# A change to a kernel

A Trainium2 kernel in raw Bass. Each change is traced through the code before it is run; then its result is given, and at the end why.

## The inputs

From the reference program:

~~~python
D_MODEL = 1024
BATCH = 1
SEQ = 512
DEPTH = 1
DEC_BATCH = 1
DEC_SEQ = 64
PAST_LEN = 512
CHUNK = 64
N_META = 16
QBLOCK = 128
EPS = 1e-6
D_SSM = 2 * D_MODEL
SSM_HEAD_DIM = 64
SSM_HEADS = D_SSM // SSM_HEAD_DIM
SSM_GROUPS = 8
SSM_HPG = SSM_HEADS // SSM_GROUPS
D_STATE = 128
CONV_W = 4
D_CONV = D_SSM + 2 * SSM_GROUPS * D_STATE
ATTN_HEADS = 16
ATTN_HEAD_DIM = 64
D_ATTN = ATTN_HEADS * ATTN_HEAD_DIM
D_FF = 2816
OFF_XBC = D_SSM
OFF_DT = OFF_XBC + D_CONV
OFF_Q = OFF_DT + SSM_HEADS
OFF_K = OFF_Q + D_ATTN
OFF_V = OFF_K + D_ATTN
OFF_F = OFF_V + D_ATTN
OFF_GS = OFF_F + ATTN_HEADS
OFF_GA = OFF_GS + D_MODEL
D_IN_PROJ = OFF_GA + D_MODEL
kernel_name = 'fox_ssd_gated_hybrid_stream'
~~~

The reference program's inputs, by name, type and shape:

~~~text
x_prompt: float32 [1, 512, 1024]
x_sample: float32 [1, 64, 1024]
cache_k: float32 [1, 1, 512, 16, 64]
cache_v: float32 [1, 1, 512, 16, 64]
cache_logf: float32 [1, 1, 512, 16]
state_ssm: float32 [1, 1, 32, 64, 128]
state_conv: float32 [1, 1, 3, 4096]
meta_tokens: float32 [16, 1024]
norm_ffn1: float32 [1, 1024]
ffn1_w_in: float32 [1, 1024, 5632]
ffn1_w_out: float32 [1, 2816, 1024]
norm_mix: float32 [1, 1024]
w_in: float32 [1, 1024, 11312]
conv_w: float32 [1, 4, 4096]
conv_b: float32 [1, 4096]
dt_bias: float32 [1, 32]
a_log: float32 [1, 32]
d_skip: float32 [1, 32]
f_bias: float32 [1, 16]
ssm_norm: float32 [1, 2048]
w_br_ssm: float32 [1, 2048, 1024]
w_br_attn: float32 [1, 1024, 1024]
w_out: float32 [1, 1024, 1024]
norm_ffn2: float32 [1, 1024]
ffn2_w_in: float32 [1, 1024, 5632]
ffn2_w_out: float32 [1, 2816, 1024]
norm_final: float32 [1024]
~~~

## The kernel

This version passes the check below. Parts that the changes do not touch are left out, as marked.

~~~python
from contextlib import ExitStack, contextmanager
import concourse.bass as bass
from concourse import mybir
F32 = mybir.dt.float32
F32R = mybir.dt.float32r
BF16 = mybir.dt.bfloat16
ALU = mybir.AluOpType
ACT = mybir.ActivationFunctionType
AX = mybir.AxisListType
P = 128
D = 1024
SAMPLE = 64
META = 16
SEQ = 512
PROMPT = META + SEQ
TOK = SAMPLE + PROMPT
PAST = 512
KT = D // P
# ... lines 19 to 38 left out
TILES = 5
ROWS = [128, 128, 128, 128, TOK - 512]
HALF = TOK // 2
# ... lines 42 to 48 left out
CHUNKS = [(0, 64), (64, 128), (128, 256), (256, 384), (384, 512), (512, TOK)]
THIRDS = [(0, 8), (8, 8), (16, 6)]
KEPT = [(0, SAMPLE), (SAMPLE + META, TOK)]
DENSE = TOK - META
# ... lines 53 to 63 left out
def looped(eng, iters, counts, pers):
    base = [c.n for c in counts]
    with eng.Fori(0, iters) as i:
        for c, p in zip(counts, pers):
            c.i, c.per = i, p
        yield i
        moved = [c.n - b for c, b in zip(counts, base)]
        assert moved == list(pers), (moved, list(pers))
    for c, b, p in zip(counts, base, pers):
        c.i, c.per, c.n = None, 0, b + p * iters
class Stream:
# ... lines 75 to 80 left out
    def all(self):
        return [self.duo, *self.uses, self.out, self.act, self.dve]
PRIMED = 2
MID = ["z", "x", "bc", "z", "x", "bc", "v", "q0", "q1", "k"]
DUOS = len(MID)
# ... lines 86 to 88 left out
OUTS = {"z": TILES, "v": TILES, "x": 2, "bc": 2, "q0": 1, "q1": 1, "k": 2, "gate": 2}
MID_OUTS = sum(OUTS[k] for k in MID[:DUOS])
GATE_OUTS = 2 * GATE_DUOS
OUT_AT = [sum(OUTS[k] for k in MID[:n]) for n in range(len(MID))]
MID_PER = [10, 5, 5, MID_OUTS, MID_OUTS, 0]
JOBS = 4 * TILES
# ... lines 95 to 102 left out
QUARTERS = {1: [(0, 0), (0, 2), (0, 3), (0, 5)], 2: [(0, 2), (0, 5), (1, 0), (1, 2)], TILES: [(0, 2), (1, 2), (2, 2), (3, 2)]}
# ... lines 104 to 130 left out
    before = {6: [("rows", 1, 0)] * (g == 0)}
# ... lines 132 to 203 left out
def freed(i, n, t):
    return i * MID_OUTS + (KT + 1 + OUT_AT[n] + t + 1)
# ... lines 206 to 210 left out
    before = PAST if t == 0 else t * P - SAMPLE
    return before, before + ROWS[t]
def key_blocks(t):
    return TILES if t == 0 else t + 1
def fox_ssd_hybrid_kernel(nc, x_prompt, x_sample, cache_k, cache_v, cache_logf, state_ssm, state_conv,
# ... lines 216 to 221 left out
    with ctx:
        def sb(name, shape, dt=F32, scope=ctx):
            return scope.enter_context(nc.sbuf_tensor(name, shape, dt))
        def sem(name):
            return ctx.enter_context(nc.semaphore(name))
        h_spill = nc.dram_tensor("h_spill", [P, KT * TOK], F32).ap()
        oa_spill = nc.dram_tensor("oa_spill", [KT, P, TOK], F32).ap()
        os_spill = nc.dram_tensor("os_spill", [2 * KT, P, TOK], F32).ap()
        acs_rows = nc.dram_tensor("acs_rows", [SSM_HEADS, TOK], F32).ap()
# ... lines 231 to 235 left out
        xah = sb("xah", [P, KT, TOK], F32R)
        xal = sb("xal", [P, KT, TOK], F32R)
# ... lines 238 to 245 left out
        tokt = sb("tokt", [P, TILES, P])
        scanm = sb("scanm", [48, TOK])
# ... lines 248 to 250 left out
        passed, met = sem("passed"), sem("met")
# ... lines 252 to 265 left out
        with ExitStack() as s:
            F1 = ffn_buffers(s, "1", ("h", "rs", "full", "xbh", "xbl", "act", "ss"), TOK)
            xin = sb("xin", [P, TILES, D], F32, s)
            prow = sb("prow", [P, 3, P], F32, s)
        with ExitStack() as s:
            sb("t_behind_h", [P, KT + 3, TOK], F32, s)
            tcol = sb("tcol", [48, 8], F32, s)
            tx = sb("tx", [48, TOK], F32, s)
            tb = sb("tb", [48, TOK], F32, s)
            tsteps = sb("tsteps", [48, TOK], F32, s)
            tsum = sb("tsum", [48, TOK], F32, s)
            tdec = sb("tdec", [32, TOK], F32, s)
            tstack = sb("tstack", [P, TOK], F32, s)
# ... lines 279 to 283 left out
            lft = sb("lft", [P, TILES, 64], F32, s)
            one16 = sb("one16", [16, PAST], F32, s)
        with ExitStack() as s:
            qz = sb("qz", [P, 4, TOK], F32, s)
            kT = sb("kT", [P, 2, TOK], F32, s)
            vt = sb("vt", [P, TILES, 256], F32, s)
# ... lines 290 to 294 left out
            brow = sb("brow", [P, 4, TOK], F32, s)
            dec = sb("dec", [P, 4, TILES], F32, s)
# ... lines 297 to 299 left out
            zs = sb("zs", [P, 2, TILES, 256], F32, s)
            sraw = sb("sraw", [P, 2, P], F32, s)
            cv = sb("cv", [P, 4, TOK], F32, s)
            with ExitStack() as g:
# ... lines 304 to 312 left out
                yg = sb("yg", [P, TILES, 256], F32, g)
# ... lines 314 to 318 left out
                yT = sb("yT", [P, 2, TOK], F32, g)
                cst = yT[0:3, :, 0:512]
            with ExitStack() as g:
                bias = sb("bias", [P, 2, PAST + P + PROMPT], F32, g)
                p0 = sb("p0", [P, PAST + P], F32, g)
                pp = sb("pp", [P, 2, TOK], F32, g)
                pt = sb("pt", [P, 2, TILES * P], F32, g)
                kcr = pt[:, :, :].rearrange("p a b -> p (a b)")[:, 0:PAST * 2].rearrange("p (a c) -> p a c", a=4)
                otok = sb("otok", [P, TILES, 256], F32, g)
                ktok = sb("ktok", [P, TILES, 256], F32, g)
                oT = pp
                mx = sb("mx", [P, 4], F32, g)
                rsum = sb("rsum", [P, 4], F32, g)
                rinv = sb("rinv", [P, 4], F32, g)
        with ExitStack() as s:
            sb("x_behind_z", [P, 19516], F32, s)
            xuh = sb("xuh", [P, KT, TOK], F32R, s)
            xul = sb("xul", [P, KT, TOK], F32R, s)
        with ExitStack() as s:
            G2 = ffn_buffers(s, "2", ("xbh", "full", "act", "rs"), DENSE)
            gates = sb("gates", [P, 2 * KT, DENSE], F32, s)
            G2.update(ffn_buffers(s, "2", ("h", "xbl", "ss"), DENSE))
            ytok = gates[:, 0:9, :].rearrange("p a b -> p (a b)")[:, 0:TILES * D].rearrange(
                "p (t c) -> p t c", t=TILES)
        x_in = sem("x_in")
        par_in, consts, par_T, par_ready = sem("par_in"), sem("consts"), sem("par_T"), sem("par_ready")
        raw_ready = [sem("raw_ready0"), sem("raw_ready1")]
        hi_ready, split_done, key_split = sem("hi_ready"), sem("split_done"), sem("key_split")
        cleared = sem("cleared")
        lin_out, act_free, dve_free = sem("lin_out"), sem("act_free"), sem("dve_free")
        gated, full_ready, xhi_ready, x_ready = sem("gated"), sem("full_ready"), sem("xhi_ready"), sem("x_ready")
        sq_ready, sq_used, ss_ready, ss_summed = sem("sq_ready"), sem("sq_used"), sem("ss_ready"), sem("ss_summed")
# ... lines 351 to 357 stand in the diff
        z_used, hist_ready = sem("z_used"), sem("hist_ready")
        tap0_ready, taps_done, tanh_ready, cv_done = sem("tap0_ready"), sem("taps_done"), sem("tanh_ready"), sem("cv_done")
        brow_in, sraw_in, sraw_T, sini_ready = sem("brow_in"), sem("sraw_in"), sem("sraw_T"), sem("sini_ready")
        dec_ready, cst_T, cst_ready, cst_out = sem("dec_ready"), sem("cst_T"), sem("cst_ready"), sem("cst_out")
        xb_T, xb_ready, cb_ready, cbm_ready = sem("xb_T"), sem("xb_ready"), sem("cb_ready"), sem("cbm_ready")
        seg_ready, e_ready, m_ready, xd_ready = sem("seg_ready"), sem("e_ready"), sem("m_ready"), sem("xd_ready")
        st_ready, s_ready, yo_ready, yd_ready = sem("st_ready"), sem("s_ready"), sem("yo_ready"), sem("yd_ready")
        y_used, yg_ready, sq_done, rv_ready = sem("y_used"), sem("yg_ready"), sem("sq_done"), sem("rv_ready")
        rt_ready, yn_ready, yT_T, yT_ready, yT_out = (sem(n) for n in ("rt_ready", "yn_ready", "yT_T", "yT_ready", "yT_out"))
        st_sample = sem("st_sample")
        sf_T, sto_ready, sto_out = sem("sf_T"), sem("sto_ready"), sem("sto_out")
        kc_in, vc_in, kc_T, kc_ready = sem("kc_in"), sem("vc_in"), sem("kc_T"), sem("kc_ready")
        ktok_T, ktok_ready, k_out, v_out = sem("ktok_T"), sem("ktok_ready"), sem("k_out"), sem("v_out")
        bias_in = [sem("bias_in0"), sem("bias_in1")]
        qk_ready, s_free, p_ready, p_T = (sem(n) for n in ("qk_ready", "s_free", "p_ready", "p_T"))
        pt_ready, pv_ready, o_ready, pz_ready = sem("pt_ready"), sem("pv_ready"), sem("o_ready"), sem("pz_ready")
        o_T, oT_ready, oT_out = sem("o_T"), sem("oT_ready"), sem("oT_out")
        stage_in = [sem("stage_in0"), sem("stage_in1")]
        fin_T, fin_ready, y_out = sem("fin_T"), sem("fin_ready"), sem("y_out")
        def rows_of(w):
            return w[0].rearrange("(k p) n -> p k n", p=P)
        win1, wout1, winp = rows_of(ffn1_w_in), rows_of(ffn1_w_out), rows_of(w_in)
        win2, wout2 = rows_of(ffn2_w_in), rows_of(ffn2_w_out)
        wbs, wba, wo = rows_of(w_br_ssm), rows_of(w_br_attn), rows_of(w_out)
        def state_rows(s, g):
            return s[0, 0].rearrange("(g h) p n -> g (h p) n", h=4)[bass.ds(g, 1)].rearrange(
                "g (j q) n -> q (g j) n", q=P)
        def scores(t):
            before, n = score_span(t)
            return p0[:, 0:n] if t == 0 else pp[0:ROWS[t], t % 2, SAMPLE:SAMPLE + n]
        X_MIX = KT + FF // P + 2 * KT
        SPLITS_MIX = FF // P + 3 * 4 + 2
        block = ctx.enter_context(nc.Block())
        @block.sync
        def _(sp):
# ... lines 393 to 399 left out
            def r(slot, k0, k1, c0, c1):
                return raw[:, slot, k0:k1, c0:c1]
# ... lines 402 to 407 left out
            def ffn(win, wout, slots):
                for t0, nt in THIRDS:
                    with looped(sp, nt // 2, st.all(), [2, 1, 1, 0, 0, 0]) as i:
                        for n, s in enumerate(slots):
                            pair(s, win, i * 256 + (t0 + n) * P, FF)
                    with looped(sp, 2, st.all(), [2, 1, 1, 0, 0, 0]) as i:
# ... lines 414 to 456 left out
            def mid(now, steps):
                for step in flat(steps):
# ... lines 459 to 475 left out
                    elif kind == "cst":
                        sp.wait_ge(cst_ready, i * 2 + (PRIMED + g + 1))
                        for k, dst in enumerate((conv_sample[0, 0], conv_prompt[0, 0])):
                            for c0, n, off in ((0, 256, i * 512 + 256 * g), (256, P, i * 256 + (D_SSM + P * g)),
                                               (384, P, i * 256 + (D_SSM + D + P * g))):
                                sp.dma_start(dst[:, bass.ds(off, n)], cst[:, k, c0:c0 + n]).then_inc(cst_out, 16)
# ... lines 482 to 493 left out
                        sp.dma_start(kcr[:, :, :], cached(cache_k, i * 256)).then_inc(kc_in, 16)
                        load_bias(i, 0)
                        load_bias(i, 1)
                        sp.dma_start(vc[:, :, :], cached(cache_v, i * 256)).then_inc(vc_in, 16)
                    elif kind == "cache":
                        sp.wait_ge(act_free, i * MID_OUTS + (KT + 1 + OUT_AT[7]))
                        store_rows(v_sample, v_prompt, i * 256, vt, v_out)
                        sp.wait_ge(ktok_ready, i * 3 + 3)
                        store_rows(k_sample, k_prompt, i * 256, ktok, k_out)
                    elif kind == "half" and g in (10, 20):
                        hh = g // 10 + 1
                        sp.wait_ge(s_free, i * JOBS + (PRIMED + 5 * (hh - 1)))
                        load_bias(i, hh)
                    elif kind == "leave":
                        sp.wait_ge(oT_ready, i * 2 + (PRIMED + 2))
                        sp.dma_start(oa_spill[bass.ds(i * 2, 2)].rearrange("j p t -> p j t"), oT[:, :, :]).then_inc(oT_out, 16)
                        sp.wait_ge(k_out, i * 64 + 64)
                        sp.wait_ge(v_out, i * 64 + 64)
                        sp.wait_ge(oT_out, i * 16 + 16)
                        sp.sem_inc(heads_left, 1)
            for n in range(3):
                load_mid(0, n)
            sp.wait_ge(t_dve, 4)
            sp.dma_start(acs_rows, tsum[0:32, :]).then_inc(t_out, 16)
            sp.dma_start(bias0_rows, nb0[:, :, :]).then_inc(t_out, 16)
            sp.dma_start(biasp_rows, nbp[:, :]).then_inc(t_out, 16)
            sp.wait_ge(t_act, 4)
            sp.dma_start(logf_sample[0, 0], lft[0:64, 0, 32:48]).then_inc(t_out, 16)
            sp.dma_start(logf_prompt[0, 0, 0:64], lft[64:128, 0, 32:48]).then_inc(t_out, 16)
            sp.dma_start(logf_prompt[0, 0, 64:448].rearrange("(t p) h -> p t h", p=P), lft[:, 1:4, 32:48]).then_inc(t_out, 16)
            sp.dma_start(logf_prompt[0, 0, 448:528], lft[0:80, 4, 32:48]).then_inc(t_out, 16)
# ... lines 525 to 531 stand in the diff
            for w in (wbs[:, 0:KT], wbs[:, KT:2 * KT], wo):
                with looped(sp, 2, st.all(), [2, 1, 1, 0, 0, 0]) as i:
                    for n, s in enumerate((1, 0)):
                        wide(s, w, i * 512 + n * 256)
            ffn(win2, wout2, (1, 0))
            for f in (KT // 2, KT):
                c = slice((f - KT // 2) * P, f * P)
                sp.wait_ge(fin_ready, f)
                sp.dma_start(y_prompt[0, 64:448, c].rearrange("(t p) c -> p t c", p=P), ytok[:, 1:4, c]).then_inc(y_out, 16)
                sp.dma_start(y_sample[0, :, c], ytok[0:64, 0, c]).then_inc(y_out, 16)
                sp.dma_start(y_prompt[0, 0:64, c], ytok[64:128, 0, c]).then_inc(y_out, 16)
                sp.dma_start(y_prompt[0, 448:512, c], ytok[0:64, 4, c]).then_inc(y_out, 16)
            sp.wait_ge(y_out, 128)
        @block.gpsimd
        def _(pool):
            chain = Count()
            def link(ins):
                ins.then_inc(gch, 1)
                pool.wait_ge(gch, chain.up())
            def settle():
                pool.sem_inc(passed, 1)
            pool.sem_inc(z_used, PRIMED)
            for dst, src in ((xin[0:64, 0, :], x_sample[0]), (xin[64:80, 0, :], meta_tokens),
                             (xin[80:128, 0, :], x_prompt[0, 0:48]),
                             (xin[:, 1:4, :], x_prompt[0, 48:432].rearrange("(t p) c -> p t c", p=P)),
                             (xin[0:80, 4, :], x_prompt[0, 432:512])):
                pool.dma_start(dst, src).then_inc(x_in, 16)
            link(pool.memset(ident[:, :], 0.0))
            link(pool.affine_select(out=ident[:, :], in_=ident[:, :], compare_op=ALU.not_equal, fill=1.0,
                                    base=0, pattern=[[-1, P]], channel_multiplier=1))
# ... lines 562 to 573 left out
            for c0, _ in CHUNKS:
                pool.memset(scanm[0:32, c0:c0 + 1], 0.0)
            pool.memset(scanm[32:48, 64:65], 0.0).then_inc(consts, 1)
            pool.wait_ge(dve_free, PRIMED + 3 * KT)
            pool.dma_start(h_spill, F1["h"][:, :, :].rearrange("p k t -> p (k t)")).then_inc(h_out, 16)
# ... lines 579 to 589 left out
            nsplit, hparts = Count(SPLITS_MIX), Count()
            def split_quarter(slot, c, cols, other):
                if c < 3:
                    hparts.up()
                else:
                    nsplit.up()
                if other:
                    return
                if c < 3:
                    pool.wait_ge(hi_part, hparts())
                else:
                    pool.wait_ge(hi_ready, nsplit())
# ... lines 602 to 606 left out
            def mid(now, steps):
                for step in flat(steps):
# ... lines 609 to 611 left out
                    if kind == "norm":
                        if g < KT and g % 2:
                            pool.wait_ge(rsb_ready, 1)
                            if g >= 2:
                                pool.wait_ge(x_ready, X_MIX - KT + g - 1)
# ... lines 617 to 634 left out
                        pool.memset(xp[:, :, CS_ + SAMPLE:CP_], 0.0)
                        pool.tensor_copy(xp[:, 0:2, 0:3], hist[:, bass.ds(i * 4 + 2 * g, 2), :])
                        pool.tensor_copy(xp[:, 2:3, 0:3], hist[:, bass.ds(i * 2 + (16 + g), 1), :])
                        pool.tensor_copy(xp[:, 3:4, 0:3], hist[:, bass.ds(i * 2 + (24 + g), 1), :]).then_inc(hist_ready, 1)
                    elif kind == "s1":
                        t = step[2]
                        m, b, hs, tau = ROWS[t], (t + g) % 2, i * 8 + 4 * g, PRIMED + 5 * g + t
                        xv = xbt[0:m, b, 0:256].rearrange("p (h c) -> p h c", h=4)
                        pool.wait_ge(xb_ready, i * 10 + (tau + 1))
                        pool.wait_ge(yd_ready, i * 10 + (tau - 1))
                        pool.wait_ge(y_used, i * 10 + (tau - 1))
                        for dst, src in ((xd, tokt[0:m, t, bass.ds(hs + 32, 4)]), (xdd, tokt[0:m, t, bass.ds(hs + 64, 4)]),
                                         (xsk, dsk[0:m, bass.ds(hs, 4)])):
                            last = pool.tensor_tensor(dst[0:m, b, :].rearrange("p (h c) -> p h c", h=4), xv,
                                                      src.unsqueeze(2).to_broadcast([m, 4, HD]), ALU.mult)
                        last.then_inc(xd_ready, 1)
                    elif kind == "fetch":
                        pool.wait_ge(ssd_left, i + 1)
                        settle()
                        pool.memset(pp[:, :, 0:SAMPLE], 0.0).then_inc(pz_ready, 1)
                    elif kind == "stage":
                        pool.wait_ge(heads_left, 4 + g)
                        settle()
                        k0, k1 = ((0, 5), (5, KT))[g]
                        to = 0
                        for c0, c1 in KEPT:
                            pool.dma_start(G2["h"][:, k0:k1, to:to + c1 - c0], oa_spill[k0:k1, :, c0:c1].rearrange("j p t -> p j t"))\
                                .then_inc(stage_in[g], 16)
                            to += c1 - c0
            mid(0, FIRST_STEPS)
# ... lines 665 to 671 stand in the diff
            for src, t0 in ((os_spill, 0), (os_spill, KT)):
                with looped(pool, 4, [], []) as i:
                    for b in range(2):
                        pool.wait_ge(x_ready, i * 2 + (n + b - 1))
                        settle()
                        to = 0
                        for c0, c1 in KEPT:
                            pool.dma_start(G2["full"][:, b, to:to + c1 - c0],
                                           src[bass.ds(i * 2 + (t0 + b), 1), :, c0:c1].rearrange("o p t -> p (o t)"))\
# ... lines 681 to 691 stand in the diff
            chain, full, roots, scaled = Count(), Count(), Count(), Count()
            half = HALF
            for s in (sq_done, dec_ready, cst_ready, xb_ready, yT_ready, sto_ready, oT_ready):
                act.sem_inc(s, PRIMED)
            def link(ins):
                ins.then_inc(ach, 1)
                act.wait_ge(ach, chain.up())
            def split(slot, free_at, cols=256):
                act.wait_ge(raw_ready[slot], split_uses(slot))
                act.wait_ge(lin_out, free_at)
                act.activation(wh[:, slot, :, 0:cols], raw[:, slot, :, 0:cols], ACT.Copy).then_inc(hi_ready, 1)
            def split_quarter(slot, c, free_at, cols):
                if c == 0:
                    act.wait_ge(raw_ready[slot], split_uses(slot))
                    act.wait_ge(lin_out, free_at)
                k = slice(2 * c, 2 * c + 2)
                act.activation(wh[:, slot, k, 0:cols], raw[:, slot, k, 0:cols], ACT.Copy).then_inc(hi_ready if c == 3 else hi_part, 1)
            def split_uses(slot):
                st.uses[slot].up()
                u = st.uses[slot]
                return u.n * 32 if u.i is None or u.per == 0 else u.i * (32 * u.per) + u.n * 32
            def square(m):
                if m >= 3:
                    act.wait_ge(sq_used, roots.n * (KT - 1) + m - 2)
                dst = G["ss"][:, :] if m == 0 else G["full"][:, m % 2, :]
                act.activation(dst, G["h"][:, m, :], ACT.Square).then_inc(sq_ready, 1)
            def root(b):
                act.wait_ge(ss_summed, roots.up())
                act.activation(in_quarters(G["rs"][:, :]), spare(b, half), ACT.Sqrt, scale=1.0 / D, bias=epsb[:, 0:1])\
                    .then_inc(root_ready, 1)
# ... lines 722 to 724 left out
            def ffn(slots, hh, b, last=False):
# ... lines 726 to 732 left out
                for t0, nt in THIRDS:
# ... lines 734 to 747 left out
                    with looped(act, nt // 2 - (t0 == 0), st.all() + [full], [2, 1, 1, 4, 0, 0, 2]) as i:
# ... lines 749 to 755 left out
                    if t0 + nt < FF // P:
                        with looped(act, 2, st.all(), [2, 1, 1, 4, 0, 0]) as i:
# ... lines 758 to 774 left out
            G = F1
# ... lines 776 to 794 left out
            for f in range(KT):
                act.wait_ge(lin_out, f + 1)
                upper_g(xah, f, NORM_FFN1, bank(4 + 2 * (f % 2), TOK))
                act.activation(G["h"][:, f, :], bank(4 + 2 * (f % 2), TOK), ACT.Copy).then_inc(act_free, 1)
# ... lines 799 to 811 left out
            def stage(i, n):
                k = n - 1
                if 0 <= k < JOBS:
# ... lines 815 to 819 left out
                    act.activation(pt[:, k % 2, :].rearrange("p (b q) -> p b q", b=TILES)[:, 0:nb, 0:m],
                                   bank(6, TILES * P).rearrange("p (b q) -> p b q", b=TILES)[:, 0:nb, 0:m],
# ... lines 822 to 830 left out
            def mid(now, steps):
                for step in flat(steps):
# ... lines 833 to 878 left out
                    elif kind == "rsrow":
                        act.wait_ge(rsb_T, 1)
                        act.activation(F1["rs"][:, :], bank(4, TOK), ACT.Copy).then_inc(rsb_ready, 1)
# ... lines 882 to 892 left out
                    elif kind == "t4":
                        act.wait_ge(t_pe, 2)
                        tk = bank(6, TILES * P).rearrange("p (t c) -> p t c", t=TILES)
                        act.activation(tokt[:, 0:4, :], tk[:, 0:4, :], ACT.Copy)
                        act.activation(tokt[0:80, 4, :], tk[0:80, 4, :], ACT.Copy)
                        lt = bank(4, TILES * 64).rearrange("p (t c) -> p t c", t=TILES)
                        act.activation(lft[:, 0:4, 0:48], lt[:, 0:4, 0:48], ACT.Copy)
                        act.activation(lft[0:80, 4, 0:48], lt[0:80, 4, 0:48], ACT.Copy).then_inc(t_act, 1)
                    elif kind == "prep":
# ... lines 902 to 908 left out
                        act.activation(dec[:, :, 4], brow[:, :, TOK - 1], ACT.Exp).then_inc(dec_ready, 1)
# ... lines 910 to 947 left out
                    elif kind == "s3":
                        for j, b in enumerate((6, 4)):
                            act.wait_ge(yT_T, i * 4 + (PRIMED + 2 * g + j + 1))
                            if j == 0:
                                act.wait_ge(cst_out, i * 192 + 96 * (g + 1))
                            act.activation(yT[:, j, :], bank(b, TOK), ACT.Copy,
                                           scale=par[:, bass.ds(i * 4 + (PC_SSMN + 2 * g + j), 1)]).then_inc(yT_ready, 1)
                    elif kind == "s4":
                        act.wait_ge(sf_T, i * 2 + (PRIMED + g + 1))
                        if g:
                            act.wait_ge(sto_out, i * 64 + 32)
                        act.activation(sto[:, :, :].rearrange("p a b -> p (a b)"), bank(6, 512), ACT.Copy).then_inc(sto_ready, 1)
                    elif kind == "enter":
                        act.wait_ge(ssd_left, i + 1)
                        for n in range(3):
                            act.wait_ge(ktok_T, i * 3 + (n + 1))
                            m, t1 = ROWS[2 * n], min(2 * n + 2, TILES)
                            act.activation(ktok[0:m, 2 * n:t1, :].rearrange("p t c -> p (t c)"), bank(4 + n, 256 * (t1 - 2 * n), m),
                                           ACT.Copy).then_inc(ktok_ready, 1)
                    elif kind == "cache":
                        for p in range(2):
                            act.wait_ge(kc_T, i * 2 + (p + 1))
                            act.activation(kcT[:, p, :], bank(7 - 3 * p, PAST), ACT.Copy).then_inc(kc_ready, 1)
                    elif kind == "leave":
                        for p in range(2):
                            act.wait_ge(o_T, i * 2 + (p + 1))
                            act.activation(oT[:, p, :], bank(4 + 2 * p, TOK), ACT.Copy).then_inc(oT_ready, 1)
                    elif kind == "oa":
                        if g == 0:
                            act.wait_ge(stage_in[0], 32)
# ... lines 978 to 984 stand in the diff
            stage = [Count(1), Count(1)]
            def x_upper(dst, k, b):
                u = stage[b]
                u.up()
                act.wait_ge(stage_in[b], u.n * 32 if u.i is None else u.i * (32 * u.per) + u.n * 32)
                act.activation(dst[:, bass.ds(k, 1), 0:2 * half], G["full"][:, b:b + 1, :], ACT.Copy).then_inc(xhi_ready, 1)
            for part, dst in enumerate((xah, G["xbh"], xah)):
                act.wait_ge(lin_out, st.out())
                loads = part < 2
                with looped(act, 2, st.all() + stage, [2, 1, 1, 4, 0, 4] + [2 * loads, 2 * loads]) as i:
                    for n, s in enumerate((1, 0)):
                        split(1 - s, st.out())
                        st.duo.up()
                        for u in range(2):
                            m = i * 4 + (2 * n + u)
                            st.out.up()
                            st.dve.up()
                            if loads:
                                x_upper(dst, m, u)
                            else:
                                act.wait_ge(dve_free, PRIMED + st.dve())
                                act.activation(dst[:, bass.ds(m, 1), 0:2 * half], G["h"][:, bass.ds(m, 1), :], ACT.Copy).then_inc(xhi_ready, 1)
            for n, s in enumerate((1, 0, 1, 0)):
                split(1 - s, st.out())
                st.duo.up()
                for u in range(2):
                    st.out.up()
                    st.dve.up()
                    m = 2 * n + u
                    act.wait_ge(dve_free, PRIMED + st.dve())
# ... lines 1015 to 1027 left out
        def _(dve):
            st = Stream()
            chain, full, xhi, nsplit = Count(), Count(), Count(), Count()
# ... lines 1031 to 1033 left out
            def link(ins):
                ins.then_inc(dch, 1)
                dve.wait_ge(dch, chain.up())
            def split(slot, cols=256):
                dve.wait_ge(hi_ready, nsplit.up())
                dve.tensor_tensor(wl[:, slot, :, 0:cols], raw[:, slot, :, 0:cols], wh[:, slot, :, 0:cols].bitcast(F32), ALU.subtract)\
                    .then_inc(split_done, 1)
            def x_lower(dst, k, src, hi):
                dve.wait_ge(xhi_ready, xhi.up())
                dve.tensor_tensor(dst[:, bass.ds(k, 1), 0:2 * half], src, hi[:, bass.ds(k, 1), 0:2 * half].bitcast(F32), ALU.subtract)\
                    .then_inc(x_ready, 1)
            def lower_g(dst, hi, m, which):
                dve.wait_ge(xhi_ready, xhi.up())
                dve.scalar_tensor_tensor(out=dst[:, m, 0:2 * half], in0=G["h"][:, m, :],
                                         scalar=par[:, PC_NORM + KT * which + m:PC_NORM + KT * which + m + 1],
                                         in1=hi[:, m, 0:2 * half].bitcast(F32), op0=ALU.mult, op1=ALU.subtract).then_inc(x_ready, 1)
# ... lines 1050 to 1072 left out
            def ffn(slots, hh, hl, last=False):
# ... lines 1074 to 1088 left out
                for t0, nt in THIRDS:
# ... lines 1090 to 1098 left out
                    with looped(dve, nt // 2 - (t0 == 0), st.all() + [full, xhi, nsplit, hid, chain], [2, 1, 1, 4, 0, 0, 2, 2, 2, 2, 2]) as i:
# ... lines 1100 to 1102 left out
                    if t0 + nt < FF // P:
                        with looped(dve, 2, st.all() + [nsplit], [2, 1, 1, 4, 0, 4, 2]) as i:
# ... lines 1105 to 1123 left out
            roots, hid, squares, hparts = Count(), Count(), Count(), Count()
            dve.wait_ge(consts, 2)
            G = F1
# ... lines 1127 to 1164 left out
            def mid(now, steps):
                for step in flat(steps):
# ... lines 1167 to 1169 left out
                    elif kind == "norm":
                        if g < KT and g % 2 == 0:
                            dve.wait_ge(rsb_ready, 1)
                            if g >= 2:
                                dve.wait_ge(x_ready, X_MIX - KT + g - 1)
                            dve.tensor_tensor(F1["full"][:, 0, :], F1["h"][:, g, :], F1["rs"][:, :], ALU.mult).then_inc(sc_ready, 1)
                        if g:
                            k = g - 1
                            dve.wait_ge(xhi_ready, xhi.up())
                            dve.scalar_tensor_tensor(out=xal[:, k, :], in0=F1["full"][:, k % 2, :],
                                                     scalar=par[:, PC_NORM + KT * NORM_MIX + k:PC_NORM + KT * NORM_MIX + k + 1],
                                                     in1=xah[:, k, :].bitcast(F32), op0=ALU.mult, op1=ALU.subtract).then_inc(x_ready, 1)
# ... lines 1182 to 1188 left out
                    elif kind == "t2":
# ... lines 1190 to 1194 left out
                        for n, (c0, c1) in enumerate(CHUNKS):
                            ins = dve.tensor_scalar(tdec[:, c0:c1], tsum[0:32, c0:c1], -1.0, tsum[0:32, c1 - 1:c1], ALU.mult, ALU.add)
# ... lines 1197 to 1212 left out
                    elif kind == "split":
                        c, s = step[2], 1 - MID_SLOT[g]
                        if c < 3:
                            hparts.up()
                        else:
                            nsplit.up()
                        if shared(g, c):
                            dve.wait_ge(hi_part, hparts())
# ... lines 1221 to 1224 left out
                    elif kind == "tap":
# ... lines 1226 to 1228 left out
                        else:
                            dve.wait_ge(dch, chain())
# ... lines 1231 to 1234 left out
                        if tap < 3:
                            ins.then_inc(dch, 1)
                            chain.up()
                        else:
                            ins.then_inc(taps_done, 1)
                    elif kind == "conv":
# ... lines 1241 to 1244 left out
                        for c0, c1, to in ((0, SAMPLE, 0), (CP_ - CS_, CO, SAMPLE)):
                            ins = dve.scalar_tensor_tensor(out=cv[:, j, to:to + c1 - c0], in0=th[:, c0:c1], scalar=1.0,
                                                           in1=cvt[:, j % 2, c0:c1], op0=ALU.add, op1=ALU.mult)
# ... lines 1248 to 1291 left out
                        dve.wait_ge(yd_ready, i * 10 + (PRIMED + tau + 1))
                        dve.wait_ge(yg_ready, i * 10 + (PRIMED + tau))
                        dve.tensor_tensor(by_head(y1[0:m, :]), by_head(bank(6, 256, m)),
                                          heads4(tokt[0:m, t, bass.ds(i * 8 + (96 + 4 * g), 4)], m), ALU.mult)
                        dve.wait_ge(xd_ready, i * 10 + (tau + 1))
                        dve.tensor_tensor(y2[0:m, :], bank(6, 256, m, at=256), xsk[0:m, tau % 2, :], ALU.add).then_inc(y_used, 1)
                        dve.wait_ge(y_used, i * 10 + (PRIMED + tau + 1))
                        link(dve.tensor_tensor(y1[0:m, :], y1[0:m, :], y2[0:m, :], ALU.add))
                        if t == 0:
                            dve.wait_ge(z_used, i * 10 + (PRIMED + 5 * g + 5))
                            dve.wait_ge(yT_T, i * 4 + (PRIMED + 2 * g))
                        dve.scalar_tensor_tensor(out=yg[0:m, t, :], in0=y1[0:m, :], scalar=0.5, in1=zs[0:m, g, t, :],
                                                 op0=ALU.mult, op1=ALU.mult).then_inc(yg_ready, 1)
                    elif kind == "s3a":
                        dve.wait_ge(sq_done, i * 10 + (PRIMED + 5 * g + 5))
                        parts = (ssq[:, 0:4], ssq[0:80, 4:5])
                        for a in parts:
                            ins = dve.tensor_scalar(a, a, 1.0 / 256, EPS, ALU.mult, ALU.add)
                        link(ins)
                        for a in parts:
                            ins = dve.reciprocal(a, a)
                        ins.then_inc(rv_ready, 1)
                    elif kind == "s3b":
                        dve.wait_ge(rt_ready, i * 2 + (g + 1))
                        for t in range(TILES):
                            a = yg[0:ROWS[t], t, :]
                            ins = dve.tensor_scalar(a, a, ssq[0:ROWS[t], t:t + 1], None, ALU.mult)
                        ins.then_inc(yn_ready, 1)
                    elif kind == "enter":
                        dve.wait_ge(ssd_left, i + 1)
# ... lines 1322 to 1328 stand in the diff
            st.out.up(4 * MID_OUTS + GATE_OUTS)
            G = G2
            dve.wait_ge(split_done, PRIMED + SPLITS_MIX + 4 * DUOS + GATE_DUOS)
            dve.wait_ge(act_free, KT + 1 + 4 * MID_OUTS + GATE_OUTS)
            for part, (hi, lo) in enumerate(((xah, xal), (G["xbh"], G["xbl"]), (xah, xal))):
                with looped(dve, 2, [nsplit, xhi, st.out, st.dve, chain], [2, 4, 4, 4, 4 * (part in (1, 2))]) as i:
                    for n, s in enumerate((1, 0)):
                        split(1 - s)
                        for u in range(2):
                            m, b = i * 4 + (2 * n + u), 2 * (2 * n + u)
                            if part < 2:
                                x_lower(lo, m, G["full"][:, u:u + 1, :], hi)
                            dve.wait_ge(lin_out, st.out.up())
                            hm = in_halves(G["h"][:, bass.ds(m, 1), :].rearrange("p o t -> p (o t)"))
                            gt = in_halves(gates[:, bass.ds(m + 8 * (part > 0), 1), :].rearrange("p o t -> p (o t)"))
                            to = hm if part == 0 else in_halves(G["act"][:, :])
                            if part:
                                dve.wait_ge(dve_free, st.dve(PRIMED))
                            ins = dve.scalar_tensor_tensor(out=to, in0=gt, scalar=1.0, in1=halves(b, half=half), op0=ALU.add, op1=ALU.mult)
                            if part:
                                link(ins)
                                ins = dve.tensor_tensor(hm, hm, to, ALU.add)
                            ins.then_inc(dve_free, 1)
                            st.dve.up()
# ... lines 1353 to 1363 stand in the diff
                        gather(m - 1)
            dve.wait_ge(dve_free, st.dve(PRIMED))
            lower_g(G["xbl"], G["xbh"], KT - 1, NORM_FFN2)
            gather(KT - 1)
            ffn((1, 0), xah, xal, last=True)
            dve.wait_ge(root_ready, roots.up())
            dve.reciprocal(rcol[:, 0:4], rcol[:, 0:4])
            dve.reciprocal(rcol[0:64, 4:5], rcol[0:64, 4:5]).then_inc(rs_ready, 1)
            dve.wait_ge(rs_ready, roots())
            for f in range(KT):
                dve.wait_ge(fin_T, PRIMED + f + 1)
                pv = bank(2 * (f % 4), TILES * P).rearrange("p (t c) -> p t c", t=TILES)
                dve.tensor_tensor(ytok[:, 0:4, f * P:(f + 1) * P], pv[:, 0:4, :],
                                  rcol[:, 0:4].unsqueeze(2).to_broadcast([P, 4, P]), ALU.mult)
                dve.tensor_scalar(ytok[0:64, 4, f * P:(f + 1) * P], pv[0:64, 4, :], rcol[0:64, 4:5], None, ALU.mult).then_inc(fin_ready, 1)
        @block.tensor
        def _(pe):
            st = Stream()
            xr, full, hid, roots = Count(), Count(), Count(), Count()
            half = HALF
            for s in (cst_T, sraw_T, st_ready, yo_ready, yd_ready, yT_T, sf_T, fin_T):
                pe.sem_inc(s, PRIMED)
            def duo_split():
                pe.wait_ge(split_done, st.duo(PRIMED + 1))
                st.duo.up()
            def unit(slot, j, xh, xl, nk, b, before_last=None, between=lambda at: None, tiles_after=None):
                for k in range(nk):
                    if tiles_after is not None:
                        pe.wait_ge(x_ready, tiles_after + k + 1)
                    if before_last is not None and k == nk - 1:
# ... lines 1394 to 1418 left out
            def ffn(slots, xh, xl, hh, hl, sums, opening=lambda at: None):
# ... lines 1420 to 1428 left out
                for t0, nt in THIRDS:
# ... lines 1430 to 1438 left out
                    with looped(pe, nt // 2 - (t0 == 0), st.all() + [full, hid], [2, 0, 0, 4, 0, 0, 2, 2]) as i:
# ... lines 1440 to 1442 left out
                    with looped(pe, 2, st.all(), [2, 0, 0, 4, 0, 4]) as i:
                        for n, s in enumerate(slots):
                            duo_split()
                            for u in range(2):
                                pe.wait_ge(x_ready, xr() - 1)
                                pe.wait_ge(dve_free, st.dve(PRIMED - 1))
                                unit(s, u, hh, hl, nt, 2 * (2 * n + u),
                                     before_last=lambda: pe.wait_ge(x_ready, xr()))
# ... lines 1451 to 1454 left out
            G = F1
# ... lines 1456 to 1461 left out
            def feature_tile(f):
                if f >= 2:
                    pe.wait_ge(act_free, f - 1)
                for t in range(TILES):
# ... lines 1466 to 1483 left out
            for t in range(TILES):
# ... lines 1485 to 1541 left out
            def mid(i, steps):
                for step in steps:
# ... lines 1544 to 1566 left out
                    elif kind == "rsrow":
                        pe.wait_ge(rs_ready, roots())
                        for t in range(TILES):
# ... lines 1570 to 1579 left out
                    elif kind == "t4":
                        pe.wait_ge(t_dve, 3)
                        pe.wait_ge(t_act, 3)
                        for t in range(TILES):
# ... lines 1584 to 1639 left out
                    elif kind == "s3":
                        pe.wait_ge(yn_ready, i * 2 + (g + 1))
                        pe.wait_ge(y_used, i * 10 + (PRIMED + 5 * g + 5))
                        pe.wait_ge(s_ready, i * 10 + (PRIMED + 5 * g + 5))
                        for j, b in enumerate((6, 4)):
                            for t in range(TILES):
                                ins = turn(bank(b, ROWS[t], at=t * P), yg[0:ROWS[t], t, j * P:(j + 1) * P])
                            ins.then_inc(yT_T, 1)
                    elif kind == "s4":
                        pe.wait_ge(yT_ready, i * 4 + (PRIMED + 2 * g + 1))
                        for k, s in enumerate((sfin[:, :], spr[:, 0, :])):
                            for j in range(2):
                                ins = turn(bank(6, P, at=256 * k + j * P), s[:, j * P:(j + 1) * P])
                        ins.then_inc(sf_T, 1)
                    elif kind == "enter":
                        pe.wait_ge(act_free, i * MID_OUTS + (KT + 1 + MID_OUTS))
                        pe.wait_ge(sto_ready, i * 2 + (PRIMED + 2))
                        pe.wait_ge(yT_ready, i * 4 + (PRIMED + 4))
                        for n in range(3):
                            for t in range(2 * n, min(2 * n + 2, TILES)):
                                for p in range(2):
                                    ins = turn(bank(4 + n, P, ROWS[t], at=t % 2 * 256 + p * P), kT[:, p, t * P:t * P + ROWS[t]])
                            ins.then_inc(ktok_T, 1)
                    elif kind == "cache":
                        pe.wait_ge(kc_in, i * 16 + 16)
                        pe.wait_ge(ktok_ready, i * 3 + 1)
                        for p in range(2):
                            for a in range(4):
                                ins = turn(bank(7 - 3 * p, P, at=a * P), kcr[:, a, p * P:(p + 1) * P])
                            ins.then_inc(kc_T, 1)
                    elif kind == "leave":
                        pe.wait_ge(o_ready, i * JOBS + JOBS)
                        for p in range(2):
                            for t in range(TILES):
# ... lines 1674 to 1680 stand in the diff
            pe.wait_ge(oT_ready, PRIMED + 8)
            pe.wait_ge(s_free, PRIMED + 4 * JOBS)
            pe.wait_ge(act_free, st.act())
            for xh, xl in ((G["xbh"], G["xbl"]), (xah, xal), (G["xbh"], G["xbl"]), (xah, xal)):
                xr.up(KT)
                for n, s in enumerate((1, 0, 1, 0)):
                    duo_split()
                    for u in range(2):
                        pe.wait_ge(dve_free, st.dve(PRIMED - 1))
                        unit(s, u, xh, xl, KT, 2 * (2 * (n % 2) + u), tiles_after=xr() - KT if n == u == 0 else None)
                        st.dve.up()
            xr.up(KT)
            ffn((1, 0), G["xbh"], G["xbl"], xah, xal, (0, 1, 2, 4))
            pe.wait_ge(ss_ready, roots.up())
            for t in range(TILES):
                m = DENSE_ROWS[t]
                ins = pe.matmul(bank(7, 1, m, at=504 + t), G["ss"][:, t * P:t * P + m], ones[:, 0:1], start=True, stop=True)
            ins.then_inc(ss_summed, 1)
            for f in range(KT):
                pe.wait_ge(sc_ready, KT // 2 + f + 1)
                if f == 3:
                    pe.wait_ge(root_ready, roots())
                if f >= 4:
                    pe.wait_ge(fin_ready, f - 3)
                for t in range(TILES):
                    m = DENSE_ROWS[t]
                    ins = turn(bank(2 * (f % 4), P, m, at=t * P), G["full"][:, f % 2, t * P:t * P + m])
                ins.then_inc(fin_T, 1)
_INS = ["x_prompt", "x_sample", "cache_k", "cache_v", "cache_logf", "state_ssm", "state_conv", "meta_tokens",
        "norm_ffn1", "ffn1_w_in", "ffn1_w_out", "norm_mix", "w_in", "conv_w", "conv_b", "dt_bias", "a_log", "d_skip",
# ... lines 1711 to 1730 left out
~~~

## The check

Each version is built for the chip and then run in the instruction-level simulator with its race detector on. The run must end, and the outputs must be finite and agree with the reference within bounds. A version can fail by a data race, a semaphore race, a deadlock, NaN or inf, wrong values, a read of memory that it has not written, or a refusal by the build. The simulator fills memory that was never written with NaN and refuses most reads of bytes that still belong to an earlier tile.

## Change 1, to the kernel above

~~~diff
--- before.py
+++ after.py
@@ -351,7 +351,7 @@
         root_ready, rs_ready, a_ready, sc_ready = sem("root_ready"), sem("rs_ready"), sem("a_ready"), sem("sc_ready")
         hi_part = sem("hi_part")
         rsb_T, rsb_ready, odd_ready = sem("rsb_T"), sem("rsb_ready"), sem("odd_ready")
-        h_out, h_back = sem("h_out"), sem("h_back")
+        h_out, h_back = sem("h_out"), [sem("h_back%d" % n) for n in range(KT // 2)]
         dch, ach, gch = sem("dch"), sem("ach"), sem("gch")
         t_pool, t_dve, t_act, t_pe, t_in, t_out = (sem("t_" + n) for n in ("pool", "dve", "act", "pe", "in", "out"))
         heads_left, ssd_left = sem("heads_left"), sem("ssd_left")
@@ -525,7 +525,7 @@
             sp.wait_ge(t_out, 16 * 7)
             sp.sem_inc(heads_left, 1)
             mid(0, FIRST_STEPS)
-            with looped(sp, 3, st.all(), MID_PER[:3] + [0, 0, 0]) as i:
+            for i in range(3):
                 mid(i, LOOP_STEPS)
             mid(3, LAST_STEPS)
             load_late(GATE_DUOS + 3)
@@ -665,7 +665,7 @@
             pool.wait_ge(h_out, 16)
             pool.wait_ge(x_ready, X_MIX)
             link(pool.memset(qz[:, :, :], 0.0))
-            with looped(pool, 3, [chain, nsplit, hparts], [2 * TILES, 10, 30]) as i:
+            for i in range(3):
                 mid(i, LOOP_STEPS)
             mid(3, LAST_STEPS)
             n = X_MIX + KT
@@ -681,11 +681,12 @@
                                 .then_inc(stage_in[b], 16)
                             to += c1 - c0
                 n += KT
-            pool.wait_ge(x_ready, n + KT)
-            to = 0
-            for c0, c1 in KEPT:
-                pool.dma_start(G2["h"][:, :, to:to + c1 - c0], h_spill.rearrange("p (k t) -> p k t", k=KT)[:, :, c0:c1]).then_inc(h_back, 16)
-                to += c1 - c0
+            for k in range(KT):
+                pool.wait_ge(x_ready, n + k + 1)
+                to = 0
+                for c0, c1 in KEPT:
+                    pool.dma_start(G2["h"][:, k, to:to + c1 - c0], h_spill[:, k * TOK + c0:k * TOK + c1]).then_inc(h_back[k // 2], 16)
+                    to += c1 - c0
         @block.scalar
         def _(act):
             st = Stream()
@@ -978,7 +979,7 @@
                             act.wait_ge(stage_in[1], 32)
                         act.activation(G2["xbh"][:, g, :], G2["h"][:, g, :], ACT.Copy).then_inc(xhi_ready, 1)
             mid(0, FIRST_STEPS)
-            with looped(act, 3, st.all() + [chain], MID_PER + [0]) as i:
+            for i in range(3):
                 mid(i, LOOP_STEPS)
             mid(3, LAST_STEPS)
             G, half = G2, DENSE // 2
@@ -1322,7 +1323,7 @@
                     elif kind == "oa":
                         x_lower(G2["xbl"], g, G2["h"][:, g:g + 1, :], G2["xbh"])
             mid(0, FIRST_STEPS)
-            with looped(dve, 3, [chain, nsplit, hparts], [48, 10, 30]) as i:
+            for i in range(3):
                 mid(i, LOOP_STEPS)
             half = DENSE // 2
             mid(3, LAST_STEPS)
@@ -1353,11 +1354,12 @@
                             if part == 2:
                                 dve.wait_ge(dve_free, st.dve(PRIMED))
                                 x_lower(lo, m, G["h"][:, bass.ds(m, 1), :], hi)
-            dve.wait_ge(h_back, 32)
             for n, s in enumerate((1, 0, 1, 0)):
                 split(1 - s)
                 for u in range(2):
                     m = 2 * n + u
+                    if u == 0:
+                        dve.wait_ge(h_back[n], 64)
                     add_to_h(m, 2 * (m % 4), False)
                     if m:
                         lower_g(G["xbl"], G["xbh"], m - 1, NORM_FFN2)
@@ -1674,7 +1676,7 @@
                                 ins = turn(bank(4 + 2 * p, ROWS[t], at=t * P), otok[0:ROWS[t], t, p * P:(p + 1) * P])
                             ins.then_inc(o_T, 1)
             mid(0, FIRST_STEPS)
-            with looped(pe, 3, st.all(), [10, 0, 0, MID_OUTS, MID_OUTS, 0]) as i:
+            for i in range(3):
                 mid(i, LOOP_STEPS)
             mid(3, LAST_STEPS)
             G, half = G2, DENSE // 2
~~~

### Trace

1. The diff, in order.
- Semaphores: `h_back` becomes a list of KT // 2 = 4 semaphores, where it was one.
- sp, pool, act, dve, pe: each `with looped(eng, 3, ...)` around `mid(i, LOOP_STEPS)` becomes `for i in range(3)`.
- pool, tail: one wait `x_ready >= n + KT` and two whole-`h` DMAs become, for each k, a wait `x_ready >= n + k + 1` and two DMAs into `G2["h"][:, k, ...]` from `h_spill[:, k * TOK + c0:k * TOK + c1]`, which increment `h_back[k // 2]`.
- dve, tail: `dve.wait_ge(h_back, 32)` goes; `dve.wait_ge(h_back[n], 64)` comes at `u == 0`, before `add_to_h`.

2. Semaphore budget. The printed `sem(...)` calls come to roughly 110 names, and three more are added. The Trainium skill's overview gives 256 semaphores per NeuronCore; of the 256 on the core some are reserved. The names `h_back0` to `h_back3` are new and distinct. No space problem here.

3. Do the counts agree after unrolling? `looped` records `base`, runs the body once in Python, asserts `moved == list(pers)`, then sets `c.n = b + p * iters`. For sp, `MID_PER[:3]` is 10, 5, 5: three plain trips raise `duo` by 30 and each `uses` by 15, the same as b + p*3. For pool, `chain` rises 2*TILES = 10 a trip, `nsplit` 10, `hparts` 30. For dve the figures are 48, 10, 30. For pe they are 10, 0, 0, MID_OUTS, MID_OUTS, 0. The assertion held in the passing code, so each trip moves each listed count by its `per`, and the final values match.

4. Does the value inside a trip agree? `split_uses` shows the form: `u.n * 32 if u.i is None or u.per == 0 else u.i * (32 * u.per) + u.n * 32`. Take act's `uses[0]` with base b and per 5. In the middle trip, i = 1, the first split had 160 + (b+1)*32. Unrolled, `u.i` is None and n is already b+5+1, giving (b+6)*32 = 160 + (b+1)*32. Equal. In the last trip, 320 + (b+1)*32 equals (b+11)*32. The waits written directly on i, such as `xb_ready, i * 10 + (tau + 1)`, take the same numbers with i = 0, 1, 2.

5. Could a counter outside the lists move in the loop body? On dve, `xhi.up()` appears in "norm" and, through `x_lower`, in "oa". On pe, `xr` and `roots` are raised only outside `mid`. Which kinds stand in `LOOP_STEPS` is left out. A counter that moved there unlisted would have given one fixed wait value in all three trips of the old loop, and then a total short by two trips afterwards. For dve's `st.out`, the line `st.out.up(4 * MID_OUTS + GATE_OUTS)` after the phase shows that it does not move inside. No printed line gives an unlisted mover.

6. Are plain integers legal where a loop register stood? `mid(0, FIRST_STEPS)` and `mid(3, LAST_STEPS)` already pass integers to the same functions, with forms such as `bass.ds(i * 4 + ..., 1)`. The smallest printed values stay positive: pool's `yd_ready, i * 10 + (tau - 1)` starts at 1, with tau = 2. No engine loses a wait; only the branch goes. The old loop's printed lines contain no drain or barrier that ordered memory. Whether `Fori` inserts one is not printed.

7. Source and destination of the new DMAs. `h_spill` is [P, KT*TOK], filled from `F1["h"]` as `p k t -> p (k t)`, with TOK = 592. Row k column c lies at k*592 + c, which is what the new slice names. KEPT is (0, 64) and (80, 592): widths 64 and 512, landing at columns 0 and 64, in total 576 = DENSE. For k = 7 the end is 7*592 + 592 = 4736 = KT*TOK, in bounds. Destination `[:, k, to:to+w]` is [128, w], as is the source. Pool had waited `h_out >= 16` earlier, so the spill is complete. The dtype is the same, so there is no cast.

8. Can the refill of row k overwrite an `h` row still in use? After the two passes, n = X_MIX + KT + 2*KT. X_MIX + KT counts up to the "oa" step's 8 `x_lower`s, and parts 0 and 1 give 8 each. Part 2 then issues `x_lower(lo, m, G["h"]...)` in order m = i*4 + 2n + u, i.e. 0 to 7. So `x_ready >= n + 1` means that part 2's m = 0 is complete, and n + 8 that m = 7 is. The middle case, k = 4, waits for n + 5, which is m = 4, in the second trip. The former n + KT agrees with the last.

9. Who else touches `h[m]` in part 2? DVE writes `hm` and increments `dve_free`; act waits `dve_free`, copies `G["h"]` row m into `xah` and increments `xhi_ready`; `x_lower` waits `xhi_ready`, reads `h[m]` and increments `x_ready`. So all accesses of row m come before that increment. Later rows are separate bytes, so refilling row 0 while DVE adds into row 3 is disjoint. PE reads `xah`/`xal`, not `h`. Act's tail waits `dve_free` before its work on row m. This closes the overwrite question by the `xhi_ready` and `x_ready` chain.

10. Could another increment meet pool's wait too soon? From part 0 on, the printed `x_ready` increments all come from DVE, in program order: `x_lower`, then `lower_g` in the tail. The tail's first `lower_g` follows part 2's last `x_lower`, so it cannot stand in for it. Both DMAs of a row follow the wait on the same queue, so neither issues before it.

11. The reading side. Row k gives 2 * 16 = 32; rows 2j and 2j+1 give 64 on `h_back[j]`. DVE's tail has n = 0..3 and m = 2n + u, so at n = 0 it waits for rows 0 and 1, at n = 3 for rows 6 and 7. The DMA page of the Trainium skill warns that a partial count with several DMAs in flight proves nothing. Here 64 is the full total of the four DMAs on that semaphore, so it cannot pass early; the four separate semaphores avoid a partial count. `lower_g` for m - 1 uses a row already waited for. The body of `add_to_h` is left out; its argument m names its own row.

12. Can it lock? Pool needs n + 8 at most, which part 2 delivers before DVE's first `h_back` wait. `split(1 - s)` precedes that wait and depends on `hi_ready` from act, which does not wait on `h_back`. No cycle arises.

13. Weighing. The riskiest new access is the early DMA into `G2["h"]` row k while part 2 still runs; `pool.wait_ge(x_ready, n + k + 1)` closes it through act's `xhi_ready`. The unrolling preserves every count that can be evaluated. What remains is the unprinted part of `mid`. The forecast is that the check is met.

Verdict before the run: it passes the check (chance of passing: 88 in 100).

### Result

The version passed the check. It also gave the right result on a Trainium2 chip.

## Why change 1 passed

A near version failed with a semaphore race:

~~~text
SemaphoreRace: DVE (I-8327) waits for semaphore $133 h_back >= 32, which can be met by Pool (I-2101) (incremented it to 16), Pool (I-2102) (incremented it to 32) and also by Pool (I-2122) (incremented it to 240), Pool (I-2123) (incremented it to 256): on hardware the wait may pass after either.
~~~

From that version to this one:

~~~diff
--- before.py
+++ after.py
@@ -352,5 +352,5 @@
         hi_part = sem("hi_part")
         rsb_T, rsb_ready, odd_ready = sem("rsb_T"), sem("rsb_ready"), sem("odd_ready")
-        h_out, h_back = sem("h_out"), sem("h_back")
+        h_out, h_back = sem("h_out"), [sem("h_back%d" % n) for n in range(KT // 2)]
         dch, ach, gch = sem("dch"), sem("ach"), sem("gch")
         t_pool, t_dve, t_act, t_pe, t_in, t_out = (sem("t_" + n) for n in ("pool", "dve", "act", "pe", "in", "out"))
@@ -686,5 +686,5 @@
                 to = 0
                 for c0, c1 in KEPT:
-                    pool.dma_start(G2["h"][:, k, to:to + c1 - c0], h_spill[:, k * TOK + c0:k * TOK + c1]).then_inc(h_back, 16)
+                    pool.dma_start(G2["h"][:, k, to:to + c1 - c0], h_spill[:, k * TOK + c0:k * TOK + c1]).then_inc(h_back[k // 2], 16)
                     to += c1 - c0
         @block.scalar
@@ -1359,5 +1359,6 @@
                 for u in range(2):
                     m = 2 * n + u
-                    dve.wait_ge(h_back, 32 * (m + 1))
+                    if u == 0:
+                        dve.wait_ge(h_back[n], 64)
                     add_to_h(m, 2 * (m % 4), False)
                     if m:
~~~

The place most likely to break is the row-by-row refill of `G2["h"]`, sixteen DMAs on Pool's queue, with the DVE consuming rows while later ones are still in flight. Two lines keep it right.

On the write side, `pool.wait_ge(x_ready, n + k + 1)` holds row k until part 2's `x_lower` for m = k is done.

On the read side, `dve.wait_ge(h_back[n], 64)` waits for the whole count of its semaphore: two rows, two KEPT pieces each, 16 apiece, so 4 * 16 = 64. No other DMA increments `h_back[n]`, so nothing else can bring it to 64.

The near version kept one `h_back` and waited `32 * (m + 1)`. Its message names the wait `>= 32`, meant for I-2101 and I-2102, and says that I-2122 and I-2123, which bring the count to 256, could meet it too. All sixteen DMAs shared that semaphore, and 16 * 16 = 256. The rule is in the Trainium skill's DMA page: with two DMAs in flight on one semaphore, an intermediate value does not say whose data has landed. So row 0 could have been read stale on a chip; that was not run. The passing kernel's single `h_back` was safe because `dve.wait_ge(h_back, 32)` was the total of its only two DMAs.

The trace in hindsight. The forecast was right. Step 11 decided it: 64 is the full total of the four DMAs on each semaphore, which is the difference from the near version. Steps 8 to 10 close the overwrite of `h` through `x_ready`. Step 7's offsets recount correctly: 7 * 592 + 592 = 4736.



Step 5 on unlisted counters in `LOOP_STEPS`, step 6 on what `Fori` inserts, and step 11 on the body of `add_to_h` rested on what is not printed. The pass in the simulator settles these for the check, and the right result on the chip is evidence beside it.

To carry over. When one bulk DMA with one wait is cut into pieces that are consumed as they land, check that each wait asks for the full total of a semaphore which only the awaited DMAs increment, or that every other increment of it is ordered after the wait or after the awaited increments.
